# A change to a kernel

A Trainium2 kernel in raw Bass. Each change is traced through the code before it is run; then its result is given, and at the end why.

## The inputs

From the reference program:

~~~python
D_MODEL = 1024
BATCH = 1
SEQ = 2048
DEPTH = 1
HEAD_DIM = 64
MIX_WIDTH = D_MODEL
RWKV_WIDTH = MIX_WIDTH // 2
ATTN_WIDTH = MIX_WIDTH - RWKV_WIDTH
RWKV_HEADS = RWKV_WIDTH // HEAD_DIM
ATTN_Q_HEADS = ATTN_WIDTH // HEAD_DIM
ATTN_KV_HEADS = 2
ATTN_GROUP = ATTN_Q_HEADS // ATTN_KV_HEADS
DECAY_LORA = 64
ICLR_LORA = 64
GATE_LORA = 128
N_DIRS = 2
WINDOW = 128
BLOCK = 128
REL_BUCKETS = 32
REL_MAX_DIST = 128
D_FF = ((8 * D_MODEL // 3 + 127) // 128) * 128
CONV_WIDTH = 3
NORM_EPS = 1e-6
LNX_EPS = 64e-5
RWKV_SPLITS = [RWKV_WIDTH, 2 * RWKV_WIDTH, 3 * RWKV_WIDTH,
               3 * RWKV_WIDTH + DECAY_LORA, 3 * RWKV_WIDTH + DECAY_LORA + ICLR_LORA]
RWKV_COLS = 3 * RWKV_WIDTH + DECAY_LORA + ICLR_LORA + GATE_LORA
KV_COLS = ATTN_KV_HEADS * HEAD_DIM
ATTN_COLS = ATTN_WIDTH + 2 * KV_COLS
N_IN = RWKV_COLS + ATTN_COLS
kernel_name = "hybrid_rwkv7_swa_convglu_encoder"
_drawn_inputs = setup_inputs
def setup_inputs(seed: int = 0) -> dict:
    key = jax.random.key(seed)
    ks = jax.random.split(key, 26)
    L, C = DEPTH, RWKV_WIDTH
    nrm = lambda k, shape, s: jax.random.normal(k, shape, jnp.float32) * s
    return {
        "x": nrm(ks[0], (BATCH, SEQ, D_MODEL), 1.0),
        "g_mix": 1.0 + nrm(ks[1], (L, D_MODEL), 0.02),
        "w_in": nrm(ks[2], (L, D_MODEL, N_IN), D_MODEL ** -0.5),
        "mu_prev": jax.random.uniform(ks[3], (L, RWKV_COLS), jnp.float32, 0.0, 0.5),
        "mu_next": jax.random.uniform(ks[4], (L, RWKV_COLS), jnp.float32, 0.0, 0.5),
        "w0": jax.random.uniform(ks[5], (L, N_DIRS, C), jnp.float32, -6.5, -1.0),
        "w2": nrm(ks[6], (L, N_DIRS, DECAY_LORA, C), 0.1),
        "a0": nrm(ks[7], (L, N_DIRS, C), 0.3),
        "a2": nrm(ks[8], (L, N_DIRS, ICLR_LORA, C), 0.5 * ICLR_LORA ** -0.5),
        "g2": nrm(ks[9], (L, GATE_LORA, C), GATE_LORA ** -0.5),
        "k_k": 0.85 + nrm(ks[10], (L, C), 0.05),
        "k_a": 1.0 + nrm(ks[11], (L, C), 0.05),
        "r_k": nrm(ks[12], (L, RWKV_HEADS, HEAD_DIM), 0.1),
        "lnx_w": 1.0 + nrm(ks[13], (L, C), 0.02),
        "lnx_b": nrm(ks[14], (L, C), 0.01),
        "q_gain": 1.0 + nrm(ks[15], (L, HEAD_DIM), 0.02),
        "k_gain": 1.0 + nrm(ks[16], (L, HEAD_DIM), 0.02),
        "rel_bias": nrm(ks[17], (REL_BUCKETS, ATTN_Q_HEADS), 0.3),
        "sink": nrm(ks[18], (L, ATTN_Q_HEADS), 0.5),
        "w_out": nrm(ks[19], (L, MIX_WIDTH, D_MODEL), MIX_WIDTH ** -0.5),
        "g_ffn": 1.0 + nrm(ks[20], (L, D_MODEL), 0.02),
        "w_up": nrm(ks[21], (L, D_MODEL, 2 * D_FF), D_MODEL ** -0.5),
        "conv_w": nrm(ks[22], (L, CONV_WIDTH, 2 * D_FF), CONV_WIDTH ** -0.5),
        "conv_b": nrm(ks[23], (L, 2 * D_FF), 0.01),
        "w_down": nrm(ks[24], (L, D_FF, D_MODEL), D_FF ** -0.5),
    }
def setup_inputs(seed=0):
    import zlib
    import numpy as np
    out = dict(_drawn_inputs(seed))
    spreads = {}
    factors = {'g_mix': 3.504,
     'w2': 4.276,
     'lnx_w': 28.062,
     'lnx_b': 60.821,
     'q_gain': 8.0,
     'k_gain': 8.0,
     'rel_bias': 7.87,
     'sink': 8.0,
     'g_ffn': 12.647,
     'conv_b': 24.917}
    for name, (base, spread) in spreads.items():
        noise = np.random.default_rng([zlib.crc32(name.encode()), seed]).standard_normal(out[name].shape)
        drawn = base * np.exp(spread * noise) if base else spread * noise
        out[name] = __import__('jax').numpy.asarray(drawn.astype(out[name].dtype))
    for name, factor in factors.items():
        out[name] = (out[name] * factor).astype(out[name].dtype)
    return out
~~~

## The kernel

This version passes the check below. Parts that the changes do not touch are left out, as marked.

~~~python
from contextlib import ExitStack
import numpy as np
import concourse.bass as bass
from concourse import mybir
ALU = mybir.AluOpType
ACT = mybir.ActivationFunctionType
AX_X = mybir.AxisListType.X
F32 = mybir.dt.float32
F32R = mybir.dt.float32r
P = 128
T = 2048
DM = 1024
KD = DM // P
NT = 512
TN = T // NT
HD = 64
RW = 512
RU = RW // P
R_TILES = 14
AH = 8
L = 64
NCH = T // L
NB = T // P
FT = 22
EPS = 1e-6
LNX_EPS = 64e-5
KAPPA = float(np.exp(-0.5))
# ... lines 28 to 60 left out
def prime(eng, sems):
    for s in sems:
        eng.sem_inc(s, 1)
def product(pe, out, w_hi, w_lo, x_hi, x_lo, start, stop):
    pe.matmul(out, w_hi, x_hi, start=start, stop=False)
    pe.matmul(out, w_hi, x_lo, start=False, stop=False)
    return pe.matmul(out, w_lo, x_hi, start=False, stop=stop)
# ... lines 68 to 76 left out
        sb = lambda n, s, t=F32: ctx.enter_context(nc.sbuf_tensor("first_" + n, s, t))
        ps = lambda n, s: ctx.enter_context(nc.psum_tensor("first_" + n, s, F32))
        S = semaphores(nc, ctx, "first", [
            "const_in", "rb_in", "ones_set", "bias_row", "bias_copied", "bias_out", "gained"]
            + [f"x_in{k}" for k in range(KD)] + ["q_saved0", "q_saved1"]
            + ["x_squared", "x_summed", "x_rooted", "x_inverted", "scaled", "high", "low",
               "w_in0", "w_in1", "w_hi", "w_lo", "projected", "copied", "squared", "summed", "rooted", "inverted", "normed",
               "turned", "v_copied"])
        xt = sb("xt", [P, KD, NT])
        sq = sb("sq", [P, 2, NT])
        inv = sb("inv", [P, NT])
        w = sb("w", [P, 2, KD, P])
        w_hi = sb("w_hi", [P, 2, KD, P], F32R)
        w_lo = sb("w_lo", [P, 2, KD, P], F32R)
# ... lines 91 to 103 left out
        toks = lambda n: slice(n * NT, (n + 1) * NT)
        is_qk = lambda g: g >= 0 and g % MT < QK
        qk_count = lambda g: g // MT * QK + min(g % MT, QK)
        def done(eng, name, n):
            if n > 0:
                eng.wait_ge(S[name], n)
# ... lines 110 to 115 left out
                def load_x(n, ks):
                    for k in ks:
                        done(sp, "low", (n - 1) * KD + k + 1)
                        sp.dma_start(xt[:, k], K.d["xT"][:, k, toks(n)]).then_inc(S[f"x_in{k}"], 16)
# ... lines 120 to 204 left out
                def high(n, ks):
                    for k in ks:
                        done(act, "scaled", n * KD + k + 1)
                        nc.scalar.activation(K.h_hi[:, k, toks(n)], xt[:, k], ACT.Copy,
                                             scale=K.vec("g_mix", k)).then_inc(S["high"], 1)
                def split(g):
                    done(act, f"w_in{g % 2}", 16 * (g // 2 + 1))
                    done(act, "projected", g - 1)
                    nc.scalar.copy(w_hi[:, g % 2], w[:, g % 2]).then_inc(S["w_hi"], 1)
# ... lines 214 to 267 left out
                def split(g):
                    done(pool, "w_hi", g + 1)
                    tt(w_lo[:, g % 2], w[:, g % 2], w_hi[:, g % 2].bitcast(F32), ALU.subtract).then_inc(
                        S["w_lo"], 1)
# ... lines 272 to 284 left out
                def low(n, ks):
                    for k in ks:
                        done(dve, "high", n * KD + k + 1)
                        nc.vector.scalar_tensor_tensor(
                            out=K.h_lo[:, k, toks(n)], in0=xt[:, k], scalar=K.vec("g_mix", k),
                            in1=K.h_hi[:, k, toks(n)].bitcast(F32), op0=ALU.mult,
                            op1=ALU.subtract).then_inc(S["low"], 1)
# ... lines 292 to 330 left out
        sb = lambda n, s: ctx.enter_context(nc.sbuf_tensor("attention_" + n, s, F32))
        ps = lambda n, s: ctx.enter_context(nc.psum_tensor("attention_" + n, s, F32))
        S = semaphores(nc, ctx, "attention", [
            "bias_in", "q_in0", "q_in1", "q_zeroed", "sink_set", "end_sink", "scored", "biased", "exped", "inverted",
            "scaled_pool", "scaled_dve", "turned", "copied_even", "copied_odd", "weighed", "out_copied",
            "out_saved0", "out_saved1"])
# ... lines 337 to 341 left out
        least, den, inv = (sb(n, [P, 2, AH]) for n in ("least", "den", "inv"))
# ... lines 343 to 351 left out
        def done(eng, name, n):
            if n > 0:
                eng.wait_ge(S[name], n)
# ... lines 355 to 372 left out
                def load(b):
                    done(sp, "scored", (b - 1) * AH)
                    for j in range(2):
                        rows = slice(HD * j, HD * j + HD)
                        sp.dma_start(q[rows, b % 2, HH * j:HH * j + HH],
                                     K.q_dram[rows, :, b * P:(b + 1) * P]).then_inc(S[f"q_in{b % 2}"], 16)
# ... lines 379 to 451 left out
                def copy(i, b, h):
                    if i % 2 == 0:
                        copy_turned(act, nc.scalar.copy, i, b, "copied_even")
# ... lines 455 to 495 left out
                def copy(i, b, h):
                    if i % 2:
                        copy_turned(dve, nc.vector.tensor_copy, i, b, "copied_odd")
# ... lines 499 to 503 left out
def rwkv_project_block(nc, K):
    RKV = 3 * RU
    with ExitStack() as ctx:
        sb = lambda n, s, t=F32: ctx.enter_context(nc.sbuf_tensor("rwkv_project_" + n, s, t))
        S = semaphores(nc, ctx, "rwkv_project", ["padded", "keep_a", "keep_set", "w_in", "w_hi", "w_lo"]
                       + [f"{n}{b}" for b in range(2)
                          for n in ("projected", "copied", "mixed0", "mixed1", "mixed2", "stored")]
                       + ["lora_copied", "lora_in", "w0_in"])
        w = sb("w", [P, KD, P])
        w_hi = sb("w_hi", [P, 2, KD, P], F32R)
        w_lo = sb("w_lo", [P, 2, KD, P], F32R)
# ... lines 515 to 517 left out
        p_proj = ctx.enter_context(nc.psum_tensor("p_rwkv", [P, 2, TN, NT], F32))
# ... lines 519 to 524 left out
                def load(m):
                    sp.dma_start(w[:, :, :].rearrange("p k c -> p (k c)"),
                                 w_dram[:, bass.ds(m, 1), :]).then_inc(S["w_in"], 16)
# ... lines 528 to 563 left out
                def split(m, b):
                    act.wait_ge(S["w_in"], m * 16 + 16)
                    nc.scalar.copy(w_hi[:, b], w[:, :, :]).then_inc(S["w_hi"], 1)
# ... lines 567 to 599 left out
                def split(m, b):
                    dve.wait_ge(S["w_hi"], m + 1)
                    nc.vector.tensor_tensor(w_lo[:, b], w[:, :, :], w_hi[:, b].bitcast(F32),
                                            ALU.subtract).then_inc(S["w_lo"], 1)
# ... lines 604 to 631 left out
def gates_block(nc, K):
# ... lines 633 to 636 left out
    with ExitStack() as ctx:
        sb = lambda n, s: ctx.enter_context(nc.sbuf_tensor("gates_" + n, s, F32))
        ps = lambda n, s: ctx.enter_context(nc.psum_tensor("gates_" + n, s, F32))
        S = semaphores(nc, ctx, "gates", [
            "tok_lora", "iclr_lora", "ss", "csum", "sig", "iclr", "sq", "log", "inv", "row", "kk", "b1",
            "ones", "less", "csum_out", "keep", "kd", "kn", "w_in", "k_in0", "k_in1", "saved0", "saved1"])
# ... lines 643 to 648 left out
        inv = sb("inv", [P, RU, NT])
        iclr = sb("iclr", [P, 3, NT])
        keep = sb("keep", [P, 2, NT])
        sig = sb("sig", [P, 2, RW])
# ... lines 653 to 660 left out
        def done(eng, name, n):
            if n > 0:
                eng.wait_ge(S[name], n)
# ... lines 664 to 666 left out
        with nc.Block() as block:
# ... lines 668 to 671 left out
                def load(n):
                    sp.dma_start(keys[:, n % 2].rearrange("p c m t -> p c (m t)"),
                                 src[:, n * CN:(n + 1) * CN, RU * L:2 * RU * L]).then_inc(
                        S[f"k_in{n % 2}"], 16)
# ... lines 676 to 698 left out
            def _(pe):
# ... lines 700 to 705 left out
                def running(g, n, i, d, t):
                    done(pe, "sig", g + 1)
                    done(pe, "csum_out", g - 1)
                    for u in range(RU):
                        mm = pe.matmul(p_csum[:, g % 2, u], sig[:, g % 2, u * P:(u + 1) * P], tri[:, d],
# ... lines 711 to 826 left out
def recurrence_block(nc, K):
    LAG = 8
# ... lines 829 to 831 left out
    BL = 32
    PARTS = (0.31, 0.62, 0.93, 1.0)
    SLOTS = range(-LAG - 1, NCH)
# ... lines 835 to 837 left out
    with ExitStack() as ctx:
        def sb(n, *s):
            return [ctx.enter_context(nc.sbuf_tensor(f"rec_{n}{d}", [P, *s], F32)) for d in range(2)]
        def one(n, *s):
            return ctx.enter_context(nc.sbuf_tensor("rec_" + n, [P, *s], F32))
        S = {}
        for n in ("in_even", "in_odd", "v_even", "v_odd", "y_even", "y_odd", "raw_even", "raw_odd", "kept_even",
# ... lines 845 to 848 left out
            S[n] = [ctx.enter_context(nc.semaphore(f"rec_{n}{d}")) for d in range(2)]
# ... lines 850 to 856 stand in the diff
        bt = sb("b", RING, RU, L)
# ... lines 858 to 862 left out
        toks = sb("toks", RU, 2, L)
# ... lines 864 to 871 left out
        low = sb("low", RU, L)
# ... lines 873 to 894 left out
        def done(eng, name, d, n):
            if n > 0:
                eng.wait_ge(S[name][d], n)
# ... lines 898 to 902 left out
        def solve(eng, ops, g, i):
# ... lines 904 to 912 left out
            for b in range(BL - 1):
# ... lines 914 to 917 left out
                product = part[:, 0:n * (b + 1)].rearrange("p (a c) -> p a c", c=b + 1)
# ... lines 919 to 925 left out
        with nc.Block() as block:
            @block.sync
            def _(sp):
                gat_dram = K.gates.rearrange("c p m t -> p c (m t)")
                rkv_dram = K.rkv.rearrange("c p m t -> p c (m t)")
                def load(f):
                    for d in DIRS:
                        done(sp, "ar", d, f - 1)
                        done(sp, "b", d, f - 1)
                        done(sp, "k", d, f - 1)
                        at = at_chunk(f, d)
                        sp.dma_start(inp[d][:, f % 2, 0:4 * RU].rearrange("p m t -> p (m t)"),
                                     gat_dram[:, at, FIRST[d] * RU * L:(FIRST[d] + 4) * RU * L]).then_inc(
                            S[parity("in", f)][d], 16)
                        sp.dma_start(inp[d][:, f % 2, 4 * RU:].rearrange("p m t -> p (m t)"),
                                     rkv_dram[:, at, 0:RU * L]).then_inc(S[parity("in", f)][d], 16)
# ... lines 942 to 1105 left out
            def _(act):
# ... lines 1107 to 1161 left out
                for c in SLOTS:
                    now, ahead, front, after = live(c), live(c + 1), live(c + LAG), live(c + LAG + 1)
# ... lines 1164 to 1176 left out
            def _(pool):
                tt = nc.gpsimd.tensor_tensor
# ... lines 1179 to 1191 left out
            def _(dve):
                tt = nc.vector.tensor_tensor
# ... lines 1194 to 1266 left out
                def merge(m, d):
                    done(dve, "corner", d, m + 1)
                    right = slice(BL, L) if d == 0 else slice(0, BL)
                    tt(Z[d][:, :, right], bank[d][1][:, :, 0:BL], Z[d][:, :, right], ALU.add).then_inc(
                        S["merged"][d], 1)
                for c in SLOTS:
                    now, ahead, front = live(c), live(c + 1), live(c + LAG)
# ... lines 1274 to 1289 left out
                    if ahead:
                        for d in DIRS:
# ... lines 1292 to 1298 stand in the diff
    EARLY = 6
    LATE = 2
    SLOTS = TN * KD
    with ExitStack() as ctx:
        sb = lambda n, s, t=F32: ctx.enter_context(nc.sbuf_tensor("mix_" + n, s, t))
        ps = lambda n, s: ctx.enter_context(nc.psum_tensor("mix_" + n, s, F32))
        S = semaphores(nc, ctx, "mix", [
            "g2_in", "w_in0", "w_in1", "w_hi", "w_lo", "y_in", "k_in", "v_in", "a_in", "x_in0", "x_in1", "x_in2",
# ... lines 1307 to 1313 stand in the diff
        hi = sb("hi", [P, KD, NT], F32R)
        lo = sb("lo", [P, KD, NT], F32R)
        attn = sb("attn", [P, RU, NT])
        y = sb("y", [P, 2, CN, RU, L])
        key, rv = [mix_keys(K, d) for d in range(2)], K.rv
        g2 = sb("g2", [P, RW])
        sq = sb("sq", [P, 2, NT])
# ... lines 1321 to 1327 stand in the diff
        by_chunk = lambda ap: ap.rearrange("p (c t) -> p c t", t=L)
        flat = lambda ap: ap.rearrange("p c m t -> p c (m t)")
        ORDER = list(range(RU, KD)) + list(range(RU))
        slots = range(-EARLY - 1, SLOTS)
# ... lines 1332 to 1337 stand in the diff
        def stage(at, body):
# ... lines 1339 to 1342 left out
        with nc.Block() as block:
            @block.sync
            def _(sp):
                def load_w(m):
                    done(sp, "w_lo", m - 1)
                    sp.dma_start(w[:, m % 2], K.d["w_out"][m]).then_inc(S[f"w_in{m % 2}"], 16)
# ... lines 1349 to 1359 left out
                def load_keys(n, at, rkv, gat):
                    done(sp, "dot", n * RU)
                    for d in range(2):
                        cols = GATE[f"kd_{d}"]
                        sp.dma_start(flat(key[d]), gat[:, at, cols.start * L:cols.stop * L]).then_inc(
                            S["k_in"], 16)
                    sp.dma_start(flat(rv[:, 0]), rkv[:, at, 0:RU * L]).then_inc(S["k_in"], 16)
                    done(sp, "with_bonus", n * RU)
                    sp.dma_start(flat(rv[:, 1]), rkv[:, at, 2 * RU * L:3 * RU * L]).then_inc(S["v_in"], 16)
                def load_x(s):
                    b = s % 3
                    if s >= 3:
# ... lines 1372 to 1377 stand in the diff
                sp.dma_start(g2[:, :], K.d["g2"]).then_inc(S["g2_in"], 16)
                for s in range(3):
                    load_x(s)
                for m in range(2, KD):
                    load_w(m)
                for s in range(SLOTS):
# ... lines 1384 to 1386 left out
                    done(sp, "added", s + 1)
# ... lines 1388 to 1400 stand in the diff
                def mean(g, n, u):
# ... lines 1402 to 1419 left out
                def project(s):
# ... lines 1421 to 1424 left out
                    for i, k in enumerate(ORDER):
                        if m == 0:
                            done(pe, "lo", n * KD + i + 1)
                        mm = product(pe, p_out[:, s % 3], w_hi[:, m, k], w_lo[:, m, k], hi[:, k], lo[:, k],
# ... lines 1429 to 1431 left out
                        elif i == KD - 1:
                            mm.then_inc(S["summed"], 1)
                def norm(n):
                    done(pe, "gathered", (n + 1) * (KD - 1))
                    done(pe, "total_root", n)
                    pe.matmul(p_total[:, :], K.const("all_ones"), total[:, :], start=True, stop=True).then_inc(
                        S["total"], 1)
                for s in slots:
                    if s >= 0:
                        project(s)
                    stage(s, mean)
# ... lines 1443 to 1449 stand in the diff
                def split_w(m):
                    done(act, f"w_in{m % 2}", 16 * (m // 2 + 1))
                    nc.scalar.copy(w_hi[:, m], w[:, m % 2]).then_inc(S["w_hi"], 1)
                def high(n):
                    for i, k in enumerate(ORDER):
                        if n >= 1:
                            done(act, "used", (n - 1) * KD + i + 1)
                        if k >= RU:
                            done(act, "a_in", 16 * (n + 1))
                            op = nc.scalar.copy(hi[:, k], attn[:, k - RU])
                        else:
                            done(act, "gated", n * RU + k + 1)
                            op = nc.scalar.copy(by_chunk(hi[:, k]), y[:, 0, :, k])
                        op.then_inc(S["hi"], 1)
# ... lines 1464 to 1468 left out
                def root(g, n, u):
                    done(act, "square_mean", g + 1)
                    nc.scalar.activation(sq[:, g % 2], p_var[:, :], ACT.Ln, scale=1.0 / HD,
                                         bias=K.vec("ln_eps")).then_inc(S["log"], 1)
                    done(act, "log", g + 1)
                    nc.scalar.activation(sq[:, g % 2], sq[:, g % 2], ACT.Exp, scale=-0.5).then_inc(S["inv"], 1)
                def square_x(s):
                    done(act, "added", s + 1)
                    done(act, "gathered", gathers(s - 1) if (s - 2) % KD == 0 else gathers(s - 2))
# ... lines 1478 to 1485 stand in the diff
                    if s >= 0 and m == 0:
                        high(s // KD)
# ... lines 1488 to 1490 left out
# ... lines 1491 to 1498 stand in the diff
                tt = nc.gpsimd.tensor_tensor
                def sums(g, n, u):
                    done(pool, "y_in", 32 * (n + 1))
                    tt(y[:, 0, :, u], y[:, 0, :, u], y[:, 1, :, u], ALU.add).then_inc(S["both"], 1)
                    done(pool, "k_in", 48 * n)
                    tt(key[0][:, :, u], key[0][:, :, u], key[1][:, :, u], ALU.add).then_inc(S["key0"], 1)
                def gather(s):
# ... lines 1506 to 1512 left out
                    tt(total[:, :], x_sq[:, 0] if m == 1 else total[:, :], x_sq[:, s % 2], ALU.add).then_inc(
# ... lines 1514 to 1519 stand in the diff
            def _(dve):
                tt = nc.vector.tensor_tensor
                stt = nc.vector.scalar_tensor_tensor
                def split_w(m):
                    done(dve, "w_hi", m + 1)
                    tt(w_lo[:, m], w[:, m % 2], w_hi[:, m].bitcast(F32), ALU.subtract).then_inc(S["w_lo"], 1)
                def low(n):
                    for i, k in enumerate(ORDER):
                        done(dve, "hi", n * KD + i + 1)
                        if k >= RU:
                            op = tt(lo[:, k], attn[:, k - RU], hi[:, k].bitcast(F32), ALU.subtract)
                        else:
                            op = tt(by_chunk(lo[:, k]), y[:, 0, :, k], by_chunk(hi[:, k].bitcast(F32)),
                                    ALU.subtract)
                        op.then_inc(S["lo"], 1)
# ... lines 1535 to 1541 left out
                def gated(g, n, u):
# ... lines 1543 to 1550 left out
                    stt(out=y[:, 0, :, u], in0=y[:, 0, :, u], scalar=K.vec("lnx_b", u), in1=rv[:, 1, :, u],
                        op0=ALU.add, op1=ALU.add).then_inc(S["with_bonus"], 1)
                    done(dve, "with_bonus", g + 1)
                    done(dve, "gate", g + 1)
                    tt(y[:, 0, :, u], y[:, 0, :, u], by_chunk(p_gate[:, :]), ALU.mult).then_inc(S["gated"], 1)
                def add_x(s):
# ... lines 1557 to 1561 left out
                    done(dve, f"x_in{s % 3}", 16 * (s // 3 + 1))
# ... lines 1563 to 1570 stand in the diff
                        invert(s // KD - 1)
                    if -EARLY <= s < KD - EARLY:
                        split_w(s + EARLY)
                    stage(s - 2, gated)
# ... lines 1575 to 1580 stand in the diff
    with ExitStack() as ctx:
        sb = lambda n, s, t=F32: ctx.enter_context(nc.sbuf_tensor("up_" + n, s, t))
        by_dve = ["c0g", "c1g", "c2g", "c0v", "c1v", "c2v", "act0", "act1"]
# ... lines 1584 to 1602 stand in the diff
                body(j, False)
            body(FT - 1, True)
        with nc.Block() as block:
# ... lines 1606 to 1618 stand in the diff
                def store(j):
                    sp.wait_ge(S["act1"], j + 2)
# ... lines 1621 to 1632 stand in the diff
                        load(half + 2)
                    store(0)
                def body(j, last):
                    if not last:
                        for half in range(2):
                            sp.wait_ge(S["w_lo"], j * 2 + half + 2)
                            load(j * 2 + half + 2)
                    store(j)
                pairs(sp, first, body)
                sp.wait_ge(S["saved"], 16 * FT + 16)
# ... lines 1643 to 1659 stand in the diff
                        pe.wait_ge(S["w_lo"], j * 2 + half + 1)
                        for n in range(TN):
                            pe.wait_ge(S["copied_" + c], j * TN + n + 1)
                            quarter(half, n)
# ... lines 1664 to 1674 stand in the diff
            def _(act):
# ... lines 1676 to 1688 stand in the diff
                    act.wait_ge(S["proj_" + c], j * TN + n + 2)
                    nc.scalar.copy(raw[:, half, 1 + n * NT:1 + (n + 1) * NT],
                                   p_u[:, half, n]).then_inc(S["copied_" + c], 1)
                def gate(j):
                    act.wait_ge(S["c2g"], j + 2)
# ... lines 1694 to 1705 stand in the diff
                    split(2, 0)
# ... lines 1707 to 1719 left out
                pairs(act, first, body)
# ... lines 1721 to 1736 stand in the diff
                    dve.wait_ge(S["copied_" + c], j * TN + 2 * TN)
                    dve.wait_ge(S["act1"], j + 1)
                    if c == "v":
                        dve.wait_ge(S["saved"], j * 16 + 16)
# ... lines 1741 to 1746 left out
                    stt(out=con[:, half], in0=raw[:, half, 2:T + 2], scalar=cw(2, half, j),
                        in1=con[:, half], op0=ALU.mult, op1=ALU.add).then_inc(S["c2" + c], 1)
                def product_out(j):
                    dve.wait_ge(S["sig"], j + 2)
                    nc.vector.tensor_tensor(con[:, 0], con[:, 0], sig[:, :], ALU.mult).then_inc(S["act0"], 1)
                    dve.wait_ge(S["act0"], j + 2)
# ... lines 1753 to 1764 stand in the diff
                    taps(1, 0)
# ... lines 1766 to 1774 left out
def down_block(nc, K):
    SLOTS = FT // 2
    with ExitStack() as ctx:
        sb = lambda n, s, t=F32: ctx.enter_context(nc.sbuf_tensor("down_" + n, s, t))
        S = semaphores(nc, ctx, "down", [f"w_in{k}" for k in range(FT)] + [f"act_in{k}" for k in range(SLOTS)]
                       + ["x_in", "w_hi", "w_lo", "act_hi", "act_lo", "summed", "added", "saved"])
        w = sb("w", [P, FT, DM])
        w_hi = sb("w_hi", [P, 2, DM], F32R)
        w_lo = sb("w_lo", [P, 2, DM], F32R)
# ... lines 1784 to 1786 left out
        xt = sb("x2", [P, KD, NT])
# ... lines 1788 to 1790 left out
        x2_dram = K.x2_dram.rearrange("m p t -> p m t")
# ... lines 1792 to 1796 left out
        with nc.Block() as block:
            @block.sync
            def _(sp):
                sp.sem_inc(S["saved"], 16)
# ... lines 1801 to 1844 left out
            def _(act):
                act.sem_inc(S["summed"], 2 * KD)
                def split(n, k):
                    act.wait_ge(S["summed"], (n * FT + k + 1) * KD)
                    act.wait_ge(S[f"w_in{k}"], 16)
                    nc.scalar.copy(w_hi[:, k % 2], w[:, k]).then_inc(S["w_hi"], 1)
                    act.wait_ge(S[f"act_in{k % SLOTS}"], n * 32 + 16 * (k // SLOTS) + 16)
                    nc.scalar.copy(at_hi[:, k % 2], at[:, k % SLOTS]).then_inc(S["act_hi"], 1)
# ... lines 1853 to 1860 left out
            def _(dve):
                dve.sem_inc(S["added"], KD)
                def split(n, k):
                    dve.wait_ge(S["w_hi"], n * FT + k + 1)
                    nc.vector.tensor_tensor(w_lo[:, k % 2], w[:, k], w_hi[:, k % 2].bitcast(F32),
                                            ALU.subtract).then_inc(S["w_lo"], 1)
                    dve.wait_ge(S["act_hi"], n * FT + k + 1)
                    nc.vector.tensor_tensor(at_lo[:, k % 2], at[:, k % SLOTS], at_hi[:, k % 2].bitcast(F32),
                                            ALU.subtract).then_inc(S["act_lo"], 1)
# ... lines 1870 to 1886 left out
def build(nc, d, out):
    K = Kit()
    K.nc = nc
    K.d = d
    K.out = out
    cat, ncst = columns_at(CONST_COLS)
    vat, nvec = columns_at(VECS)
    K.vec_at = vat
    K.bias_rows = nc.dram_tensor("bias_rows", [AH, BIAS_COPIES, 512], F32, kind=d["_scratch"]).ap()
    K.rkv = nc.dram_tensor("rkv_chunks", [NCH, P, 3 * RU, L], F32, kind=d["_scratch"]).ap()
    K.gates = nc.dram_tensor("gate_chunks", [NCH, P, len(GATES) * RU, L], F32, kind=d["_scratch"]).ap()
    K.q_dram = nc.dram_tensor("q_dram", [P, AH // 2, T], F32, kind=d["_scratch"]).ap()
    K.v_chunks = nc.dram_tensor("v_chunks", [NCH, P, RU * L], F32, kind=d["_scratch"]).ap()
# ... lines 1900 to 1906 stand in the diff
        K.consts = sb("consts_sb", [P, ncst])
        K.vecs = sb("vecs_sb", [P, nvec])
        K.const = lambda n: K.consts[:, cat[n][0]:cat[n][1]]
        K.vec = lambda n, i=None: (K.vecs[:, vat[n][0]:vat[n][1]] if i is None
                                   else K.vecs[:, vat[n][0] + i:vat[n][0] + i + 1])
        phases(nc, K)
# ... lines 1913 to 1919 stand in the diff
            attention_block(nc, K)
        K.xg = right.enter_context(hold("xg", [P, T], F32, "right"))
        K.xw = small.enter_context(hold("xw", [P, T], F32, "right"))
        K.lora = small.enter_context(hold("lora", [P, 4, RW], F32, "right"))
# ... lines 1924 to 1936 stand in the diff
    import concourse.bacc as _bacc
# ... lines 1938 to 1950 left out
    w_in = g["w_in"][0]
    full = lambda v: _np.full((128, 1), v, _np.float32)
    twice = lambda a: _np.concatenate([a, a]).reshape(128, 1)
    vec = dict(eps=full(EPS), tiny=full(1e-12), ln_eps=full(LNX_EPS),
# ... lines 1955 to 1967 left out
    w_up = g["w_up"][0]
    laid = dict(
# ... lines 1970 to 1975 left out
        w_up=_np.stack([tiles(w_up[:, :FT * 128], slice(None)), tiles(w_up[:, FT * 128:], slice(None))],
# ... lines 1977 to 1988 left out
~~~

## The check

Each version is built for the chip and then run in the instruction-level simulator with its race detector on. The run must end, and the outputs must be finite and agree with the reference within bounds. A version can fail by a data race, a semaphore race, a deadlock, NaN or inf, wrong values, a read of memory that it has not written, or a refusal by the build. The simulator fills memory that was never written with NaN and refuses most reads of bytes that still belong to an earlier tile. The race detector takes semaphore waits and drains, with what follows from them, as order. Queue order serves between TensorE's matmuls and transposes, except in the row-tile case below; on another engine it does not order a compute instruction's write after an earlier compute instruction's read, whatever the distance. It also counts as data races, when nothing orders them, two engines on one PSUM bank and 32-partition quadrant, reads included; two matmuls from different row tiles of one tiling mode into one bank and quadrant; and two Pool instructions in which different Q7 cores both read or both write the same 16 partitions, the cores being counted from each operand's start partition. A wait on an engine's compute instruction covers its earlier compute instructions. Most reads of SBUF or PSUM bytes last written under another tensor's name are refused, padding included.

## Change 1, to the kernel above

~~~diff
--- before.py
+++ after.py
@@ -850,7 +850,7 @@
         G = {n: ctx.enter_context(nc.semaphore("rec_" + n)) for n in
              ("init", "mask_in", "turned", "solved", "returned", "step", "eye_zero", "eye_set", "first_quarter_in")}
         INIT = 8 + 2 * 4
-        inp = K.inp
+        inp = [K.inp[:, d] for d in range(2)]
         dec = sb("dec", RU, L + 2)
         grow = sb("grow", 2, RU, L)
         ar = sb("ar", RING, RU, 2 * L)
@@ -1292,7 +1292,7 @@
                             merge(c + 1, d)
         end_phase(nc, {(n, d): s[d] for n, s in S.items() for d in range(2)} | G)
 def mix_keys(K, d):
-    flat = K.inp[d].rearrange("p b m t -> p (b m t)")
+    flat = K.inp[:, d].rearrange("p b m t -> p (b m t)")
     return flat[:, 0:NT * RU].rearrange("p (c m t) -> p c m t", m=RU, t=L)
 def mix_block(nc, K):
     CN = NT // L
@@ -1307,7 +1307,8 @@
             "saved0", "saved1", "saved2", "both", "key0", "mean", "centred", "squared", "key1",
             "square_mean", "dot", "gate", "log", "inv", "norm0", "bonus", "with_bonus", "gated", "hi", "lo",
             "used", "summed", "added", "x_squared", "gathered", "total", "total_root", "total_inv",
-            "inv_saved"])
+            "x0_in", "x1_in", "x0_scaled", "x1_scaled", "h0_hi", "h0_lo", "h1_hi", "h1_lo", "up_w_in", "up_w_hi",
+            "up_w_lo", "ahead"])
         w = sb("w", [P, 2, KD, P])
         w_hi = sb("w_hi", [P, KD, KD, P], F32R)
         w_lo = sb("w_lo", [P, KD, KD, P], F32R)
@@ -1321,7 +1322,6 @@
         xt = sb("x", [P, 3, NT])
         x_sq = sb("x_sq", [P, 2, NT])
         total = sb("total", [P, NT])
-        inv = sb("inv", [P, NT])
         p_out = ps("p_out", [P, 3, NT])
         p_mean, p_var, p_dot, p_gate, p_total = (ps(n, [P, NT]) for n in (
             "p_mean", "p_var", "p_dot", "p_gate", "p_total"))
@@ -1332,6 +1332,14 @@
         first = lambda n: -EARLY if n == 0 else (n - 1) * KD + LATE
         item_at = {first(n) + u: (n * RU + u, n, u) for n in range(TN) for u in range(RU)}
         toks = lambda n: slice(n * NT, (n + 1) * NT)
+        x_next = y.rearrange("p j c m t -> p (j c m t)").rearrange("p (k t) -> p k t", t=NT)
+        AHEAD = (TN - 1) * KD + 1
+        def ahead(s, lag):
+            k = (s - AHEAD - lag) * 4
+            return range(k, k + 4) if 0 <= k < KD else ()
+        def weight_ahead(s, lag):
+            half = s - AHEAD - 3 - lag
+            return (half,) if half in (0, 1) else ()
         def done(eng, name, n):
             if n > 0:
                 eng.wait_ge(S[name], n)
@@ -1372,6 +1380,9 @@
                         sp.wait_ge(S[f"saved{b}"], 16 * (s // 3))
                         sp.wait_ge(S["x_squared"], s - 2)
                     sp.dma_start(xt[:, b], K.d["xT"][:, s % KD, toks(s // KD)]).then_inc(S[f"x_in{b}"], 16)
+                def load_next(n):
+                    sp.dma_start(x_next, K.x2_dram.rearrange("m p t -> p m t")[:, :, toks(n)]).then_inc(
+                        S[f"x{n}_in"], 16)
                 load_w(0)
                 load_quarter(0)
                 load_w(1)
@@ -1388,13 +1399,18 @@
                     sp.dma_start(K.x2_dram[m][:, toks(n)], xt[:, s % 3]).then_inc(S[f"saved{s % 3}"], 16)
                     if s + 3 < SLOTS:
                         load_x(s + 3)
-                    if m == 3 and n >= 1 or s == SLOTS - 1:
-                        for q in ([n - 1] if m == 3 else [n]):
-                            done(sp, "total_inv", q + 1)
-                            sp.dma_start(K.inv2_dram[:, toks(q)], inv[:, :]).then_inc(S["inv_saved"], 16)
+                    if s == AHEAD:
+                        done(sp, "lo", TN * KD)
+                        done(sp, "dot", TN * RU)
+                        load_next(0)
+                        sp.dma_start(K.up_w.rearrange("p i k c -> p i (k c)"),
+                                     K.d["w_up"].rearrange("i p k c -> p i (k c)")[:, 0:2]).then_inc(
+                            S["up_w_in"], 16)
+                    if s == AHEAD + 4:
+                        done(sp, "h0_lo", KD)
+                        load_next(1)
                 for b in range(3):
                     sp.wait_ge(S[f"saved{b}"], 16 * len(range(b, SLOTS, 3)))
-                sp.wait_ge(S["inv_saved"], 16 * TN)
             @block.tensor
             def _(pe):
                 ones = K.const("heads_ones")
@@ -1443,7 +1459,19 @@
                     stage(s - 1, sums)
                     if s > KD and s % KD == 1:
                         norm(s // KD - 1)
+                def up_ahead(half):
+                    done(pe, "up_w_lo", half + 1)
+                    for k in range(KD):
+                        mm = product(pe, K.up_p[:, half, 0], K.up_hi[:, half, k], K.up_lo[half][:, k],
+                                     K.h0_hi[:, k], K.h0_lo[:, k], k == 0, k == KD - 1)
+                    mm.then_inc(S["ahead"], 1)
+                done(pe, "h0_lo", KD)
+                done(pe, "added", SLOTS - 1)
+                up_ahead(0)
                 norm(TN - 1)
+                done(pe, "log", TN * RU)
+                up_ahead(1)
+                pe.wait_ge(S["ahead"], 2)
             @block.scalar
             def _(act):
                 act.preload_act_table_set("natural_log_exp_and_others")
@@ -1478,8 +1506,7 @@
                     nc.scalar.activation(x_sq[:, s % 2], xt[:, s % 3], ACT.Square).then_inc(S["x_squared"], 1)
                 def total_root(n):
                     done(act, "total", n + 1)
-                    done(act, "inv_saved", 16 * n)
-                    nc.scalar.activation(inv[:, :], p_total[:, :], ACT.Sqrt, scale=1.0 / DM,
+                    nc.scalar.activation(K.inv_all[:, toks(n)], p_total[:, :], ACT.Sqrt, scale=1.0 / DM,
                                          bias=K.vec("eps")).then_inc(S["total_root"], 1)
                 for s in slots:
                     m = s % KD
@@ -1491,8 +1518,21 @@
                     if s >= 0:
                         square_x(s)
                     stage(s, square)
+                    for k in ahead(s, 2):
+                        done(act, "with_bonus", TN * RU)
+                        done(act, "x0_scaled", k + 1)
+                        nc.scalar.activation(K.h0_hi[:, k], x_next[:, k], ACT.Copy,
+                                             scale=K.vec("g_ffn", k)).then_inc(S["h0_hi"], 1)
+                    for half in weight_ahead(s, 0):
+                        done(act, "up_w_in", 16)
+                        nc.scalar.copy(K.up_hi[:, half], K.up_w[:, half]).then_inc(S["up_w_hi"], 1)
                     if s > KD and m == 1:
                         total_root(s // KD - 1)
+                for k in range(KD):
+                    done(act, "added", SLOTS)
+                    done(act, "x1_scaled", k + 1)
+                    nc.scalar.activation(K.h_hi[:, k, 0:NT], x_next[:, k], ACT.Copy,
+                                         scale=K.vec("g_ffn", k)).then_inc(S["h1_hi"], 1)
                 total_root(TN - 1)
             @block.gpsimd
             def _(pool):
@@ -1514,6 +1554,16 @@
                         S["gathered"], 1)
                 for s in slots:
                     stage(s + 1, sums)
+                    for k in ahead(s, 1):
+                        done(pool, "x0_in", 16)
+                        done(pool, "total_inv", 1)
+                        tt(x_next[:, k], x_next[:, k], K.inv_all[:, toks(0)], ALU.mult).then_inc(S["x0_scaled"], 1)
+                    if s == SLOTS - 1:
+                        for k in range(KD):
+                            done(pool, "x1_in", 16)
+                            done(pool, "total_inv", 2)
+                            tt(x_next[:, k], x_next[:, k], K.inv_all[:, toks(1)], ALU.mult).then_inc(
+                                S["x1_scaled"], 1)
                     if s >= 0:
                         gather(s)
             @block.vector
@@ -1563,8 +1613,12 @@
                     tt(xt[:, s % 3], p_out[:, s % 3], xt[:, s % 3], ALU.add).then_inc(S["added"], 1)
                 def invert(n):
                     done(dve, "total_root", n + 1)
-                    nc.vector.reciprocal(inv[:, :], inv[:, :]).then_inc(S["total_inv"], 1)
+                    nc.vector.reciprocal(K.inv_all[:, toks(n)], K.inv_all[:, toks(n)]).then_inc(S["total_inv"], 1)
                 for s in slots:
+                    for half in weight_ahead(s, 1):
+                        done(dve, "up_w_hi", half + 1)
+                        tt(K.up_lo[half][:, :, :], K.up_w[:, half], K.up_hi[:, half].bitcast(F32),
+                           ALU.subtract).then_inc(S["up_w_lo"], 1)
                     if s >= 0 and s % KD == 0:
                         low(s // KD)
                     if s > KD and s % KD == 2:
@@ -1575,6 +1629,14 @@
                     if s >= 0:
                         add_x(s)
                     stage(s, centre)
+                    for k in ahead(s, 3):
+                        done(dve, "h0_hi", k + 1)
+                        stt(out=K.h0_lo[:, k], in0=x_next[:, k], scalar=K.vec("g_ffn", k),
+                            in1=K.h0_hi[:, k].bitcast(F32), op0=ALU.mult, op1=ALU.subtract).then_inc(S["h0_lo"], 1)
+                for k in range(KD):
+                    done(dve, "h1_hi", k + 1)
+                    stt(out=K.h_lo[:, k, 0:NT], in0=x_next[:, k], scalar=K.vec("g_ffn", k),
+                        in1=K.h_hi[:, k, 0:NT].bitcast(F32), op0=ALU.mult, op1=ALU.subtract).then_inc(S["h1_lo"], 1)
                 invert(TN - 1)
         end_phase(nc, S)
 def up_block(nc, K):
@@ -1584,19 +1646,19 @@
         by_act = ["copied_g", "copied_v", "sig"]
         by_pe = ["proj_g", "proj_v"]
         S = semaphores(nc, ctx, "up", by_dve + by_act + by_pe + [
-            "w_in", "w_hi", "w_lo", "padded", "saved", "x_in0", "x_in1", "inv_in", "x_scaled", "h_hi", "h_lo"])
-        w = sb("w", [P, KD, P])
-        w_hi = sb("w_hi", [P, 2, KD, P], F32R)
-        w_lo = sb("w_lo", [P, 2, KD, P], F32R)
+            "w_in", "w_hi", "w_lo", "padded", "saved", "x_in0", "x_in1", "x_scaled", "h_hi", "h_lo"])
+        w, w_hi, w_lo, con, sig = K.up_w[:, 0], K.up_hi, K.up_lo, K.up_con, K.inv_all
         raw = sb("raw", [P, 2, T + 2])
-        con = sb("con", [P, 2, T])
-        sig = sb("sig", [P, T])
         p_u = ctx.enter_context(nc.psum_tensor("up_p", [P, 2, TN, NT], F32))
         w_dram = K.d["w_up"].rearrange("i p k c -> p i (k c)")
         cw = lambda tap, half, j: K.vecs[:, bass.ds(j + (K.vec_at["conv_w"][0] + (2 * tap + half) * FT), 1)]
         cb = lambda half, j: K.vecs[:, bass.ds(j + (K.vec_at["conv_b"][0] + half * FT), 1)]
         x2 = lambda k: con[:, k // 4, (k % 4) * NT:(k % 4 + 1) * NT]
         toks = lambda n: slice(n * NT, (n + 1) * NT)
+        def h_at(n, k):
+            if n == 0:
+                return K.h0_hi[:, k], K.h0_lo[:, k]
+            return K.h_hi[:, k, toks(n - 1)], K.h_lo[:, k, toks(n - 1)]
         def pairs(eng, first, body):
             first()
             with eng.Fori(1, FT - 1) as j:
@@ -1606,13 +1668,13 @@
             @block.sync
             def _(sp):
                 sp.sem_inc(S["saved"], 16)
+                sp.sem_inc(S["w_in"], 32)
                 def load(item):
                     sp.dma_start(w[:, :, :].rearrange("p k c -> p (k c)"),
                                  w_dram[:, bass.ds(item, 1), :]).then_inc(S["w_in"], 16)
                 def load_x(n):
                     for i in range(2):
-                        if n >= 1:
-                            sp.wait_ge(S["h_lo"], (n - 1) * KD + 4 * i + 4)
+                        sp.wait_ge(S["h_lo"], (n - 2) * KD + 4 * i + 4)
                         sp.dma_start(con[:, i].rearrange("p (k t) -> p k t", t=NT),
                                      K.x2_dram.rearrange("m p t -> p m t")[:, 4 * i:4 * i + 4, toks(n)]).then_inc(
                             S[f"x_in{i}"], 16)
@@ -1621,12 +1683,7 @@
                     sp.dma_start(K.act_out.rearrange("j p t -> p j t")[:, bass.ds(j, 1), :],
                                  con[:, 1]).then_inc(S["saved"], 16)
                 def first():
-                    load(0)
-                    sp.dma_start(sig[:, :], K.inv2_dram[:, :]).then_inc(S["inv_in"], 16)
-                    load_x(0)
-                    sp.wait_ge(S["w_lo"], 1)
-                    load(1)
-                    for n in range(1, TN):
+                    for n in range(2, TN):
                         load_x(n)
                     for half in range(2):
                         sp.wait_ge(S["w_lo"], half + 2)
@@ -1643,17 +1700,19 @@
             @block.tensor
             def _(pe):
                 prime(pe, [S[n] for n in by_pe])
+                prime(pe, [S[n] for n in by_pe])
                 def quarter(half, n):
                     for k in range(KD):
-                        mm = product(pe, p_u[:, half, n], w_hi[:, half, k], w_lo[:, half, k],
-                                     K.h_hi[:, k, toks(n)], K.h_lo[:, k, toks(n)], k == 0, k == KD - 1)
+                        x_hi, x_lo = h_at(n, k)
+                        mm = product(pe, p_u[:, half, n], w_hi[:, half, k], w_lo[half][:, k],
+                                     x_hi, x_lo, k == 0, k == KD - 1)
                     mm.then_inc(S["proj_" + "gv"[half]], 1)
                 def first():
-                    for n in range(TN):
+                    for n in range(1, TN):
                         for half in range(2):
                             pe.wait_ge(S["w_lo"], half + 1)
                             if half == 0:
-                                pe.wait_ge(S["h_lo"], (n + 1) * KD)
+                                pe.wait_ge(S["h_lo"], n * KD)
                             quarter(half, n)
                 def body(j, last):
                     for half, c in enumerate("gv"):
@@ -1664,11 +1723,11 @@
                 pairs(pe, first, body)
             @block.gpsimd
             def _(pool):
-                pool.wait_ge(S["inv_in"], 16)
-                for n in range(TN):
+                pool.sem_inc(S["x_scaled"], KD)
+                for n in range(2, TN):
                     for k in range(KD):
                         if k % 4 == 0:
-                            pool.wait_ge(S[f"x_in{k // 4}"], 16 * (n + 1))
+                            pool.wait_ge(S[f"x_in{k // 4}"], 16 * (n - 1))
                         nc.gpsimd.tensor_tensor(x2(k), x2(k), sig[:, toks(n)], ALU.mult).then_inc(
                             S["x_scaled"], 1)
             @block.scalar
@@ -1676,13 +1735,15 @@
                 for c in "gv":
                     act.sem_inc(S["copied_" + c], TN)
                 prime(act, [S["sig"]])
+                act.sem_inc(S["w_hi"], 2)
+                act.sem_inc(S["h_hi"], KD)
                 def split(item, half):
                     act.wait_ge(S["w_in"], item * 16 + 16)
                     nc.scalar.copy(w_hi[:, half], w[:, :, :]).then_inc(S["w_hi"], 1)
                 def high(n):
                     for k in range(KD):
-                        act.wait_ge(S["x_scaled"], n * KD + k + 1)
-                        nc.scalar.activation(K.h_hi[:, k, toks(n)], x2(k), ACT.Copy,
+                        act.wait_ge(S["x_scaled"], (n - 1) * KD + k + 1)
+                        nc.scalar.activation(K.h_hi[:, k, toks(n - 1)], x2(k), ACT.Copy,
                                              scale=K.vec("g_ffn", k)).then_inc(S["h_hi"], 1)
                 def take(half, j, n):
                     c = "gv"[half]
@@ -1694,12 +1755,9 @@
                     act.wait_ge(S["act0"], j + 1)
                     nc.scalar.activation(sig[:, :], con[:, 0], ACT.Sigmoid).then_inc(S["sig"], 1)
                 def first():
-                    split(0, 0)
                     act.wait_ge(S["padded"], 2)
-                    high(0)
-                    split(1, 1)
                     for n in range(TN):
-                        if n + 1 < TN:
+                        if 1 <= n < TN - 1:
                             high(n + 1)
                         for half in range(2):
                             take(half, 0, n)
@@ -1721,16 +1779,18 @@
             @block.vector
             def _(dve):
                 prime(dve, [S[n] for n in by_dve])
+                dve.sem_inc(S["w_lo"], 2)
+                dve.sem_inc(S["h_lo"], KD)
                 def split(item, half):
                     dve.wait_ge(S["w_hi"], item + 1)
-                    nc.vector.tensor_tensor(w_lo[:, half], w[:, :, :], w_hi[:, half].bitcast(F32),
+                    nc.vector.tensor_tensor(w_lo[half][:, :, :], w[:, :, :], w_hi[:, half].bitcast(F32),
                                             ALU.subtract).then_inc(S["w_lo"], 1)
                 stt = nc.vector.scalar_tensor_tensor
                 def low(n):
                     for k in range(KD):
-                        dve.wait_ge(S["h_hi"], n * KD + k + 1)
-                        stt(out=K.h_lo[:, k, toks(n)], in0=x2(k), scalar=K.vec("g_ffn", k),
-                            in1=K.h_hi[:, k, toks(n)].bitcast(F32), op0=ALU.mult,
+                        dve.wait_ge(S["h_hi"], (n - 1) * KD + k + 1)
+                        stt(out=K.h_lo[:, k, toks(n - 1)], in0=x2(k), scalar=K.vec("g_ffn", k),
+                            in1=K.h_hi[:, k, toks(n - 1)].bitcast(F32), op0=ALU.mult,
                             op1=ALU.subtract).then_inc(S["h_lo"], 1)
                 def taps(half, j):
                     c = "gv"[half]
@@ -1753,12 +1813,9 @@
                     dve.wait_ge(S["c2v"], j + 2)
                     nc.vector.tensor_tensor(con[:, 1], con[:, 0], con[:, 1], ALU.mult).then_inc(S["act1"], 1)
                 def first():
-                    split(0, 0)
                     for half in range(2):
                         nc.vector.memset(raw[:, half, 0:T + 2:T + 1], 0.0).then_inc(S["padded"], 1)
-                    low(0)
-                    split(1, 1)
-                    for n in range(1, TN):
+                    for n in range(2, TN):
                         low(n)
                     taps(0, 0)
                     split(2, 0)
@@ -1900,7 +1957,6 @@
     K.attn_out = nc.dram_tensor("attn_out", [P, RU, T], F32, kind=d["_scratch"]).ap()
     K.y_dirs = nc.dram_tensor("y_dirs", [2, NCH, P, RU * L], F32, kind=d["_scratch"]).ap()
     K.x2_dram = nc.dram_tensor("x2_dram", [KD, P, T], F32, kind=d["_scratch"]).ap()
-    K.inv2_dram = nc.dram_tensor("inv2_dram", [P, T], F32, kind=d["_scratch"]).ap()
     K.act_out = nc.dram_tensor("act_out", [FT, P, T], F32, kind=d["_scratch"]).ap()
     with ExitStack() as ctx:
         sb = lambda n, s: ctx.enter_context(nc.sbuf_tensor(n, s, F32))
@@ -1913,7 +1969,8 @@
 def phases(nc, K):
     hold = lambda n, s, t=F32, side="left": nc.sbuf_tensor(n, s, t, side=side)
     wide = [P, KD, T]
-    right, small = ExitStack(), ExitStack()
+    right, small, shared = ExitStack(), ExitStack(), ExitStack()
+    right.enter_context(hold("edge", [P, L // 8], F32, "right"))
     with hold("h_hi", wide, F32R) as K.h_hi, hold("h_lo", wide, F32R) as K.h_lo:
         with hold("k_t", [P, T]) as K.k_t, hold("v_tok", [P, NB, P]) as K.v_tok:
             first_block(nc, K)
@@ -1924,13 +1981,24 @@
         rwkv_project_block(nc, K)
     gates_block(nc, K)
     small.close()
-    K.rv = right.enter_context(hold("rv", [P, 2, T // TN // L, RU, L], F32, "right"))
-    K.inp = [right.enter_context(hold(f"rec_inp{d}", [P, 2, 5 * RU, L], F32, "right")) for d in range(2)]
+    K.rv = shared.enter_context(hold("rv", [P, 2, T // TN // L, RU, L], F32, "right"))
+    K.inp = shared.enter_context(hold("rec_inp", [P, 2, 2, 5 * RU, L], F32, "right"))
+    shared.close()
+    K.h0_hi = right.enter_context(hold("h0_hi", [P, KD, NT], F32R, "right"))
+    K.h0_lo = right.enter_context(hold("h0_lo", [P, KD, NT], F32R, "right"))
+    K.up_lo = [right.enter_context(hold("up_w_lo0", [P, KD, P], F32R, "right"))]
     recurrence_block(nc, K)
+    K.up_lo.append(right.enter_context(hold("up_w_lo1", [P, KD, P], F32R, "right")))
+    K.inv_all = right.enter_context(hold("inv_all", [P, T], F32, "right"))
+    later = [P, KD, T - NT]
+    with (hold("up_w_hi", [P, 2, KD, P], F32R) as K.up_hi, hold("h2_hi", later, F32R) as K.h_hi,
+          hold("h2_lo", later, F32R) as K.h_lo, hold("up_w", [P, 2, KD, P]) as K.up_w,
+          hold("up_con", [P, 2, T]) as K.up_con, nc.psum_tensor("up_p_ahead", [P, 2, TN, NT], F32) as K.up_p):
+        pass
     mix_block(nc, K)
+    with hold("up_held", [P, 2 * KD * P + 2 * KD * (T - NT) + 2 * KD * P + 2 * T]):
+        up_block(nc, K)
     right.close()
-    with hold("h2_hi", wide, F32R) as K.h_hi, hold("h2_lo", wide, F32R) as K.h_lo:
-        up_block(nc, K)
     down_block(nc, K)
 def kernel(**inputs):
     import numpy as _np
~~~

### Trace

1. The diff, hunk by hunk.
- Recurrence and `mix_keys`: `inp` becomes slices of one tensor `K.inp`.
- Mix names: `inv` and `inv_saved` go; twelve semaphores come; `x_next` is a view of `y`; `AHEAD` = 3*8+1 = 25.
- Mix SP: the store of the inverse goes; `load_next(0)` and the `up_w` load come at slot 25, `load_next(1)` at slot 29.
- Mix PE: `up_ahead(0)` and `up_ahead(1)` write `K.up_p[:, half, 0]`.
- Mix ACT, Pool, DVE: they produce `h0_hi`, `h0_lo`, `h_hi`/`h_lo` columns 0:512, `up_hi`, `up_lo` and `inv_all`.
- Up: `w, w_hi, w_lo, con, sig` are taken from K; the x loads, the scaling and `high`/`low` for n = 0, 1, PE's product for n = 0 and the first two weight splits are removed; semaphores are primed instead.
- `phases`: `shared` closes before the h0 tensors are allocated; a `with ...: pass` fixes addresses; `up_held` covers them in `up_block`.

2. Right-side overlay. `rv` is 2\*8\*4\*64\*4 = 16 KiB and `inp` is 2\*2\*20\*64\*4 = 20 KiB. `h0_hi` 16, `h0_lo` 16 and `up_w_lo0` 4 total the same 36 KiB, so `h0_hi` lies on `rv` and the other two on `inp`. The recurrence writes under `rec_inp` and `rv` and reads under `rec_inp`; its own buffers stay off because the h0 tensors are held.

3. Left-side overlay, offsets in KiB. The mix puts `w` at 0-8, `w_hi` 8-40, `w_lo` 40-72, `hi` 72-88, `lo` 88-104, `attn` 104-112, `y` 112-128. The `with` gives `up_w_hi` 0-8, `h2_hi` 8-56 (8\*1536\*4 = 48 KiB), `h2_lo` 56-104, `up_w` 104-112, `up_con` 112-128. So `up_w` lies on `attn` and `up_con` on `y`. `up_held` is 2048+24576+2048+4096 = 32768 floats = 128 KiB, an exact cover; `raw` falls after it.

4. Space. The mix left side is 146 KiB with `g2` 2, `sq` 4, `xt` 6, `x_sq` 4, `total` 2. The right side is `edge`, `xg` 8, 36, 4 and 8, or 56 KiB. That is 202 KiB plus consts and vecs. The Trainium skill's SBUF page gives about 208 KiB usable. The column counts are left out, so the total cannot be formed.

5. Does `load_next(0)` overwrite `y`, or the `up_w` load overwrite `attn`, too early? SP waits `done(sp, "lo", TN * KD)` = 32, and `low(3)` runs at slot 24, after every `hi`. Both are dead then. Are x2 rows 0 to 7 landed? `load_x(28)` at slot 25 waits `saved1` to 144, `load_x(27)` waited `saved0` to 144 and `load_x(26)` `saved2` to 128. All stores through slot 23 have landed, which also serves `load_next(1)` for slots 8 to 15.

6. Chain for token block 0: SP slot 25, Pool slots 26 and 27 (`x0_scaled` 1..8), ACT 27 and 28 (`h0_hi`), DVE 28 and 29 (`h0_lo`). SP at slot 29 waits `h0_lo` 8. DVE reaches that in slot 29 needing only x slots already loaded (`load_x(29)` ran at slot 26). No cycle. ACT's write over `rv` follows `done(act, "with_bonus", TN * RU)`; DVE's write over the keys follows its own consumption of `dot`. `load_next(1)` is behind every reader, since `h0_lo` follows `h0_hi`.

7. Weights. ACT copies at slots 28 and 29 after `up_w_in` 16; DVE subtracts at 29 and 30. `up_hi` lies on mix `w`, last read by `split_w(7)` at slot 1; ACT's later wait on `added` covers that earlier DVE read.

8. Tail. ACT's `h_hi` writes lie on mix `w_hi` and `w_lo` and wait for `added` 32, so the last product is complete. DVE's `h_lo` lies on `w_lo`, `hi` and `lo` and waits on `h1_hi`. Pool scales x1 before `gather(31)`; `x1_in` comes from SP slot 29 and `total_inv` 2 from slot 18. PE's `norm(3)` sits between the two `up_ahead` calls and ACT's `total_root(3)` after its h1 loop; the second waits for the first and not the reverse, so there is no cycle.

9. PSUM banks in the mix. By allocation order `p_out` has banks 0-2, then `p_mean` 3, `p_var` 4, `p_dot` 5, `p_gate` 6, `p_total` 7. `up_ahead(0)` writes bank 0, after `done(pe, "added", SLOTS - 1)` = 31: slot 30 used bank 0, slot 31 uses bank 1. `up_ahead(1)` writes bank 4 after `log` 16, the last printed reader of `p_var`. No collision shows.

10. Up counts. `proj_` is primed to 2 and `take(half, 0, 0)` waits 0+0+2 = 2, so it passes at once and reads the mix's result. For n = 1 PE makes 3. `x_scaled`, `h_hi`, `h_lo` begin at 8; `high(2)` waits 9, PE at n = 1 waits `h_lo` 8, at n = 2 waits 16. `load_x(2)` waits 4 and 8; Pool then waits `x_in` 16. `w_in` begins at 32 and `split(2, 0)` needs 48, given by `load(2)`. These agree.

11. Names: who last wrote each thing the up phase reads? `w_hi`, `w_lo`, `h_hi`, `h_lo`, h0 and `sig` are the same K tensors as those written in the mix, and `con` is loaded under `up_con` before its reads. `x_next` is read under `mix_y` throughout the mix, the name its DMA wrote.

12. The same question for PSUM. The mix writes `pe.matmul` results through `K.up_p`, made by `nc.psum_tensor("up_p_ahead", ...)`. The up phase keeps `p_u = ctx.enter_context(nc.psum_tensor("up_p", [P, 2, TN, NT], F32))`. PE's `first` now runs `for n in range(1, TN)`, so nothing writes `p_u[:, half, 0]` before ACT's `take(half, 0, 0)` executes `nc.scalar.copy(raw[:, half, 1 + n * NT:...], p_u[:, half, n])` with n = 0. Both tensors span all eight banks, so the addresses match: banks 0 and 4 hold the right numbers. But the last writer's name is `up_p_ahead` and the reader's is `up_p`. The check refuses most reads of bytes last written under another tensor's name. No line rebinds `p_u` to `K.up_p`, whereas five SBUF names were rebound.

13. Weighing. The overlays, the slot chain and the primed counts close. The read in step 12 happens on every schedule, as ACT's first projection copy in the up phase. If the refusal covered only SBUF, the data would be right and the version would pass; the rule is stated without that limit. The unformed SBUF total is a lesser doubt. The forecast is a refused read of PSUM bytes still belonging to `up_p_ahead`.

Verdict before the run: it reads memory that it has not written, or goes out of bounds (chance of passing: 33 in 100).

### Result

The version read memory that it had not written, or went out of bounds.

~~~text
RuntimeError: Attempt to read data for psum tensor up_p (id: 29) accessed memory that's potentially conflicting with
  - up_p_ahead (line 1996, 
~~~

## Trying a fix

Step 12 found this fault: psum tensor up_p (id: 29) is its reader `p_u`; up_p_ahead (line 1996, where the message is cut) is its writer `K.up_p`. The repair tried lets the up phase read and write through `K.up_p`; no other printed name shows the slip.

~~~diff
--- before.py
+++ after.py
@@ -1650,5 +1650,5 @@
         w, w_hi, w_lo, con, sig = K.up_w[:, 0], K.up_hi, K.up_lo, K.up_con, K.inv_all
         raw = sb("raw", [P, 2, T + 2])
-        p_u = ctx.enter_context(nc.psum_tensor("up_p", [P, 2, TN, NT], F32))
+        p_u = K.up_p
         w_dram = K.d["w_up"].rearrange("i p k c -> p i (k c)")
         cw = lambda tap, half, j: K.vecs[:, bass.ds(j + (K.vec_at["conv_w"][0] + (2 * tap + half) * FT), 1)]
~~~

`take(half, 0, 0)` now reads banks 0 and 4 under the name that `up_ahead` wrote, and every later product goes through the same tensor. The up phase then holds no PSUM allocation, which is harmless because it makes no other PSUM tensor in the printed lines. The primed counts and SBUF overlays close by recount. What remains is a race in left-out lines of the up and down phases that the refusal could have hidden. Chance of passing: 85 in 100.

The patched version passed the check.

The run confirms that the shared name ends the refusal and that no further fault shows in the simulator; the patched version was not run on a chip. The patch only quiets the check: instructions, waits and addresses stay as they were. No overlap and no part of the change is given up, but the up phase no longer reserves its PSUM, so a tensor added there could be placed on the same banks.

## Why change 1 failed

The rule is in the statement of the check: most reads of SBUF or PSUM bytes last written under another tensor's name are refused. Before the change PE's `first` ran over `range(TN)`, so each quarter was written through `p_u` before ACT copied it.

Only the checker objects. Each tensor is 16 KiB per partition, which the Trainium skill's PSUM page gives as all eight banks. The failing version on a chip: not run.

The trace in hindsight. The trace's forecast was right, and step 12 decided it.

Step 6 rests partly on a left-out line: "DVE's write over the keys follows its own consumption of `dot`". The printed order is SP's `done(sp, "dot", TN * RU)` before `load_next(0)`, on which the chain to `h0_lo` depends. Step 9 takes its banks from allocation order.

The refusal settles step 13's doubt whether the rule reaches PSUM. Both versions were built and run, so step 4's unformed space total fits; the patched version bears out, in the simulator, the overlays and counts of steps 2, 3 and 5 to 10.

To carry over. When a change moves the producer of a buffer into an earlier phase, check that the consumer reads through the tensor that the producer wrote, in PSUM as in SBUF. This check refuses most reads of the same bytes under a second name until they have been written under that name.
